# A change to a kernel

A Trainium2 kernel in Tile for eight cores. Each change is traced through the code before it is run; then its result is given, and at the end why.

## The inputs

From the reference program:

~~~python
D_MODEL = 1024
BATCH = 1
SEQ = 512
DEPTH = 1
S5_GROUPS = 16
S5_GROUP_DIM = 16
S5_WIDTH = S5_GROUPS * S5_GROUP_DIM
S5_STATE = 64
S5_DT_MIN = 1e-3
S5_DT_MAX = 1e-1
MLSTM_HEADS = 4
MLSTM_HEAD_DIM = 96
MLSTM_WIDTH = MLSTM_HEADS * MLSTM_HEAD_DIM
MLSTM_CHUNK = 128
CONV_WIDTH = 4
FOX_HEADS = 6
FOX_HEAD_DIM = 64
FOX_WIDTH = FOX_HEADS * FOX_HEAD_DIM
FOX_BLOCK = 128
N_BRANCHES = 3
FFN_HIDDEN = -(-8 * D_MODEL // (3 * 256)) * 256
EPS = 1e-6
IN_SIZES = (S5_WIDTH,
            MLSTM_WIDTH,
            MLSTM_WIDTH,
            MLSTM_WIDTH,
            MLSTM_HEADS,
            MLSTM_HEADS,
            FOX_WIDTH,
            FOX_WIDTH,
            FOX_WIDTH,
            FOX_HEADS,
            N_BRANCHES * D_MODEL)
N_IN = S5_WIDTH + 3 * MLSTM_WIDTH + 2 * MLSTM_HEADS + 3 * FOX_WIDTH + FOX_HEADS + N_BRANCHES * D_MODEL
kernel_name = 'hybrid_s5_mlstm_fox_adaln'
~~~

The reference program's inputs, by name, type and shape, before any split over the cores:

~~~text
x: bfloat16 [1, 512, 1024]
c: bfloat16 [1, 1024]
mod_w: bfloat16 [1, 1024, 6144]
mod_b: bfloat16 [1, 6144]
norm1_g: bfloat16 [1, 1024]
norm2_g: bfloat16 [1, 1024]
w_in: bfloat16 [1, 1024, 5646]
b_in: bfloat16 [1, 5646]
s5_a_re: bfloat16 [1, 16, 64]
s5_a_im: bfloat16 [1, 16, 64]
s5_log_dt: bfloat16 [1, 16]
s5_b_re: bfloat16 [1, 16, 64, 16]
s5_b_im: bfloat16 [1, 16, 64, 16]
s5_c_re: bfloat16 [1, 16, 16, 64]
s5_c_im: bfloat16 [1, 16, 16, 64]
s5_d: bfloat16 [1, 256]
s5_w_glu: bfloat16 [1, 256, 256]
mlstm_conv_w: bfloat16 [1, 4, 384]
mlstm_conv_b: bfloat16 [1, 384]
mlstm_wq: bfloat16 [1, 4, 96, 96]
mlstm_wk: bfloat16 [1, 4, 96, 96]
mlstm_norm_g: bfloat16 [1, 384]
w_up_s5: bfloat16 [1, 256, 1024]
w_up_mlstm: bfloat16 [1, 384, 1024]
w_up_fox: bfloat16 [1, 384, 1024]
w_out: bfloat16 [1, 1024, 1024]
ffn_w1: bfloat16 [1, 1024, 2816]
ffn_w3: bfloat16 [1, 1024, 2816]
ffn_w2: bfloat16 [1, 2816, 1024]
final_g: bfloat16 [1024]
~~~

## The kernel

This version passes the check below. Parts that the changes do not touch are left out, as marked.

~~~python
import math
import concourse.bass as bass
from concourse import mybir
from concourse.masks import make_identity
BF = mybir.dt.bfloat16
F32 = mybir.dt.float32
ALU = mybir.AluOpType
ACT = mybir.ActivationFunctionType
AX = mybir.AxisListType
G8 = [list(range(8))]
C8 = ("core_a", "core_b", "hbm")
EPS = 1e-6
NWARM = 7
O_QK, O_V, O_O, O_I, O_F = 256, 640, 1024, 1408, 1412
O_FQ, O_FF, O_G = 1416, 2568, 2574
NEG = -1.0e30
def input_shard_spec():
    return {
        "c": (None, C8),
        "mod_w": (None, C8, None),
        "w_up_s5": (None, None, C8),
        "w_up_mlstm": (None, None, C8),
# ... lines 23 to 36 left out
def kernel(tc, ins, outs):
    nc = tc.nc
    V, A, P, T, S = nc.vector, nc.scalar, nc.gpsimd, nc.tensor, nc.sync
# ... lines 40 to 46 left out
    def sb(shape, dt=F32, name=None, tag=None, bufs=1):
        cnt[0] += 1
        return pool.tile(shape, dt, name=f"{name}_{cnt[0]}", tag=tag or (f"a_{name}" if in_arm[0] else f"{name}_{cnt[0]}"), bufs=bufs)
    def ps(name="ps", tag="ps"):
        cnt[0] += 1
        return pp.tile([128, 512], F32, tag=tag, name=f"{name}_{cnt[0]}", bufs=5 if tag == "ps" else 3)
    def psb(name="psb"):
        cnt[0] += 1
        return pp.tile([128, 1024], BF, tag="ps", name=f"{name}_{cnt[0]}", bufs=5)
    def mm(o, l, r, start, stop):
        T.matmul(o, lhsT=l, rhs=r, start=start, stop=stop)
# ... lines 58 to 91 left out
    WHY = "the arm is only entered for these ranks"
    S.dma_start(out=cT[:], in_=ins["c"][0, :, None])
    S.dma_start(out=mw[:, 0:2048], in_=ins["mod_w"][0, :, 0:2048])
    for g in range(2):
        S.dma_start(out=cvL[64 * g:64 * g + 64, 2:3], in_=ins["s5_log_dt"][0:1, g:g + 1].broadcast_to([64, 1]))
    S.dma_start(out=cvL[:, 1:2], in_=ins["s5_a_im"][0].rearrange("g n -> (g n)")[:, None])
    S.dma_start(out=cvL[:, 0:1], in_=ins["s5_a_re"][0].rearrange("g n -> (g n)")[:, None])
# ... lines 99 to 102 left out
    def loads_rows():
        S.dma_start(out=rowsB[6:7, 0:32], in_=b_in[:, bass.ds(pid * 32, 32)])
        S.dma_start(out=rowsB[7:8, 0:32], in_=ins["s5_d"][:, :])
        S.dma_start(out=rowsB[0:3, :], in_=b_in[0, O_G:O_G + 3072].rearrange("(g n) -> g n", g=3)[:, bass.ds(pid * 128, 128)])
    def loads_mlstm(pm):
# ... lines 108 to 116 left out
        for i in range(1, 3):
            S.dma_start(out=wh[:, :, 96 * i:96 * i + 96], in_=w_in[:, :, bass.ds(pm * 96 + O_QK + 384 * i, 96)])
        S.dma_start(out=ngb[:], in_=ins["mlstm_norm_g"][0:1, bass.ds(pm * 96, 96)].broadcast_to([128, 96]))
        loads_rest()
    def loads_fox(pf, h2):
        for i in range(3):
            S.dma_start(out=wh[:, :, 128 * i:128 * i + 64], in_=w_in[:, :, bass.ds(pf * 64 + (O_FQ + 384 * i - 256), 64)])
            S.dma_start(out=wh[:, :, 128 * i + 64:128 * i + 128], in_=w_in[:, :, bass.ds(h2 * 64 + (O_FQ + 384 * i), 64)])
            if i == 0:
                S.dma_start(out=wif[:, :, 0:6], in_=w_in[:, :, O_FF:O_FF + 6])
                S.dma_start(out=brow[:, 0:1158], in_=b_in[:, O_FQ:O_G])
        loads_rows()
        loads_rest()
    def loads_rest():
# ... lines 131 to 152 left out
        for c in range(4):
            S.dma_start(out=fgb[32 * c:32 * c + 32, :], in_=ins["final_g"][None, 256 * c:256 * c + 256].broadcast_to([32, 256]))
    onesf = sb([128, 128], F32, "onesf")
    V.memset(onesf[:], 1.0)
    pre = sb([128, 1], F32, "pre")
    A.activation(pre[:], onesf[:, 0:1], ACT.Tanh)
    ident = sb([128, 128], BF, "ident")
    make_identity(nc, ident[:])
    onesb = sb([128, 128], BF, "onesb")
    V.memset(onesb[:], 1.0)
    mstrip = sb([128, 640], BF, "mstrip")
    V.memset(mstrip[:, 0:512], 0.0)
# ... lines 165 to 175 left out
    NA = 138
    Lc = sb([128, NA], F32, "Lc")
    P.iota(Lc[:, 0:5], pattern=[[1, 5]], base=0, channel_multiplier=0, allow_small_or_imprecise_dtypes=True)
    P.iota(Lc[:, 5:9], pattern=[[-1, 4]], base=3, channel_multiplier=0, allow_small_or_imprecise_dtypes=True)
    P.memset(Lc[:, 9:10], 0.5)
    P.iota(Lc[:, 10:138], pattern=[[1, 128]], base=0, channel_multiplier=0, allow_small_or_imprecise_dtypes=True)
    identf = sb([128, 128], F32, "identf")
    V.tensor_copy(identf[:], ident[:])
    R4 = sb([32, 4, 32], F32, "R4")
    V.tensor_copy(R4[:], identf[0:32, None, 0:32].broadcast_to([32, 4, 32]))
    bb = sb([128, 2, 32], F32, "bb")
    P.memset(bb[:], 0.0)
# ... lines 188 to 198 left out
    with nc.allow_low_precision("a 0/1 matrix"):
        V.tensor_reduce(out=E16[:], in_=ident[:].rearrange("p (r q) -> p q r", q=16), axis=AX.X, op=ALU.add)
    V.tensor_reduce(out=E32[:], in_=identf[:].rearrange("p (c q) -> p q c", q=32), axis=AX.X, op=ALU.add)
    E = sb([128, 2, 32], BF, "E")
# ... lines 203 to 205 left out
    G = sb([128, 4, 32], F32, "G")
    V.tensor_copy(G[:], E32[:, None, :].broadcast_to([128, 4, 32]))
    cc_ = sb([128, 1], F32, "cc")
    A.activation(cc_[:], cT[:], ACT.Tanh, scale=0.5)
    cfs = sb([128, 1], F32, "cfs")
    V.scalar_tensor_tensor(out=cfs[:], in0=cc_[:], scalar=1.0, in1=cT[:], op0=ALU.add, op1=ALU.mult)
    cf = sb([128, 2], BF, "cf")
    V.tensor_scalar(out=cf[:, 0:1], in0=cfs[:], scalar1=0.5, scalar2=None, op0=ALU.mult)
    V.scalar_tensor_tensor(out=cf[:, 1:2], in0=cfs[:], scalar=0.5, in1=cf[:, 0:1], op0=ALU.mult, op1=ALU.subtract)
    modc = sb([128, 48], F32, "modc")
    msa = sb([128, 16], F32, "msa")
    msb = sb([128, 32], F32, "msb")
    mra = sb([128, 8, 16], F32, "mra")
    mrb = sb([128, 8, 32], F32, "mrb")
    def mod_local(lo, hi, ms):
        n = hi - lo
        mp = ps("modps")
        for j in range(n):
            mm(mp[:, 2 * j:2 * j + 2], mw[:, 128 * (lo + j):128 * (lo + j) + 128], cf[:], True, True)
        V.tensor_reduce(out=ms[:], in_=mp[:, 0:2 * n].rearrange("p (n two) -> p n two", two=2), axis=AX.X, op=ALU.add)
    def mod_sum(lo, hi, mr):
        V.tensor_reduce(out=modc[:, lo:hi], in_=mr[:].rearrange("p r f -> p f r"), axis=AX.X, op=ALU.add)
        V.tensor_tensor(out=modc[:, lo:hi], in0=modc[:, lo:hi], in1=cvA[:, lo:hi], op=ALU.add)
    MAGIC = 1.5 * 2 ** 23
    dt_ = sb([128, 1], F32, "dt")
# ... lines 231 to 242 left out
    def turns(a, k, e):
        e.tensor_scalar(out=k, in0=a, scalar1=MAGIC, scalar2=None, op0=ALU.add)
        e.tensor_scalar(out=k, in0=k, scalar1=-MAGIC, scalar2=None, op0=ALU.add)
        e.tensor_tensor(out=a, in0=a, in1=k, op=ALU.subtract)
    V.tensor_tensor(out=xa[:], in0=cvS[:, 0:1], in1=dt_[:], op=ALU.mult)
    A.activation(mg[:], Lc[:, 0:10], ACT.Exp, scale=xa[:])
    A.activation(thx[:], xa[:], ACT.Tanh, scale=0.5)
    V.tensor_scalar(out=th_[:, 0:1], in0=cvS[:, 1:2], scalar1=dt_[:], scalar2=1 / (2 * math.pi), op0=ALU.mult, op1=ALU.mult)
    V.tensor_tensor(out=rden[:], in0=cvS[:, 0:1], in1=cvS[:, 0:1], op=ALU.mult)
    turns(th_[:, 0:1], kq1[:], V)
    mod_local(0, 16, msa)
    V.tensor_scalar(out=th_[:, 1:2], in0=th_[:, 0:1], scalar1=4.0, scalar2=None, op0=ALU.mult)
    turns(th_[:, 1:2], kq1[:], V)
    V.tensor_scalar(out=kq1[:], in0=cvS[:, 1:2], scalar1=cvS[:, 1:2], scalar2=rden[:], op0=ALU.mult, op1=ALU.add)
# ... lines 257 to 274 left out
    def norm1_consts():
        tp = psb("rowsAT")
        T.transpose(tp[:, 0:56], rowsA[0:56, :], ident[0:56, 0:56])
        V.tensor_copy(cvA[:], tp[:, 0:56])
        mod_sum(0, 16, mra)
        V.scalar_tensor_tensor(out=s1[:], in0=modc[:, 8:16], scalar=1.0, in1=cvA[:, 48:56], op0=ALU.add, op1=ALU.mult)
        V.tensor_copy(sh1[:, 0, :], modc[:, 0:8])
        V.tensor_tensor(out=sh1[:, 1, :], in0=modc[:, 0:8], in1=sh1[:, 0, :], op=ALU.subtract)
    for tb in range(4):
        A.activation(sqj[:], xt[:, tb, :], ACT.Square, accum_out=ssq[:, tb:tb + 1])
        tp = psb("xTp")
        for k in range(8):
            T.transpose(tp[:, 128 * k:128 * k + 128], xt[:, tb, 128 * k:128 * k + 128], ident[:])
        V.tensor_copy(xT[:, :, 128 * tb:128 * tb + 128], tp[:].rearrange("p (k t) -> p k t", k=8))
        if tb == 1:
# ... lines 290 to 292 left out
    for i in range(NWARM):
        mm(wu[:], ident[:], mw[:, 512 * (i % 4):512 * (i % 4) + 512], True, True)
    P.tensor_scalar(out=var[:], in0=ssq[:], scalar1=1.0 / 1024, scalar2=EPS, op0=ALU.mult, op1=ALU.add)
    P.tensor_tensor(out=rst[:], in0=var[:], in1=mhalf[:], op=ALU.pow)
    def bcast_cols(col, rows_=128, n=4):
        dg = sb([128, 4, 128], F32, "dg", "s_dg", 2)
        V.tensor_tensor(out=dg[:, 0:n, :], in0=identf[:, None, :].broadcast_to([128, n, 128]),
                        in1=col[:, :, None].broadcast_to([128, n, 128]), op=ALU.mult)
        bp = ps("bp")
        mm(bp[0:rows_, 0:128 * n], onesf[:, 0:rows_], dg[:, 0:n, :].rearrange("p t s -> p (t s)"), True, True)
        return bp
    rb1 = sb([128, 512], F32, "rb1")
    whs = sb([128, 8, 96], BF, "whs")
# ... lines 306 to 308 left out
    def make_rb1():
        bp = bcast_cols(rst[:])
        A.copy(rb1[:], bp[:])
    def xs_act():
        for k in (6, 7):
            A.activation(xs[:, k, :], xT[:, k, :], ACT.Copy, scale=s1[:, k:k + 1])
    def xs_dve(lo=0, hi=6):
        for k in range(lo, hi):
            V.tensor_scalar(out=xs[:, k, :], in0=xT[:, k, :], scalar1=s1[:, k:k + 1], scalar2=None, op0=ALU.mult)
    def rows_b():
        tp = psb("rowsBT")
        T.transpose(tp[:, 0:32], rowsB[:], ident[0:32, 0:32])
        V.tensor_copy(cv[:], tp[:, 0:32])
    def row_bias(o, n, nm):
        rp = ps("rp")
        for k in range(8):
            mm(rp[:, 0:n], sh1[:, 0, k:k + 1].broadcast_to([128, 128]), wh[:, k, o:o + n], k == 0, False)
        mm(rp[:, 0:n], onesb[0:1, :], browc[:, o:o + n], False, True)
        rw = sb([128, n], F32, nm)
        def out():
            V.tensor_copy(rw[:], rp[:, 0:n])
            return rw
        return out
    pw = sb([128, 2, 9], F32, "pw")
    Q = sb([128, 2, 5, 32], F32, "Q")
    X = sb([128, 2, 4, 32], BF, "X")
# ... lines 335 to 338 left out
    def bl(ap, n):
        return ap[:, :, None].broadcast_to([128, n, 32])
    def bf_(ap, n):
        return ap[:, None, :].broadcast_to([128, n, 32])
    def cmul(n, pr, pi, br, bi, outr, outi, nm, neg_i=False):
        ta = sb([128, n, 32], F32, "ta" + nm)
        tb_ = sb([128, n, 32], F32, "tb" + nm)
        P.tensor_tensor(out=ta[:], in0=bl(pr, n), in1=bf_(br, n), op=ALU.mult)
        P.tensor_tensor(out=tb_[:], in0=bl(pi, n), in1=bf_(bi, n), op=ALU.mult)
        P.tensor_tensor(out=outr, in0=ta[:], in1=tb_[:], op=ALU.subtract)
        P.tensor_tensor(out=ta[:], in0=bl(pr, n), in1=bf_(bi, n), op=ALU.mult)
        P.tensor_tensor(out=tb_[:], in0=bl(pi, n), in1=bf_(br, n), op=ALU.mult)
        P.tensor_tensor(out=ta[:] if neg_i else outi, in0=ta[:], in1=tb_[:], op=ALU.add)
        if neg_i:
            P.tensor_scalar(out=outi, in0=ta[:], scalar1=-1.0, scalar2=None, op0=ALU.mult)
    def s5_coef():
        P.tensor_tensor(out=pw[:], in0=sc[:, :, 0:9], in1=mg[:, None, 0:9].broadcast_to([128, 2, 9]), op=ALU.mult)
        sm = sb([128, 8], F32, "sm")
        are, aim, q_ = cvS[:, 0:1], cvS[:, 1:2], pw[:, 0, 1:2]
# ... lines 358 to 364 left out
        P.tensor_scalar(out=sm[:, 4:5], in0=q_, scalar1=are, scalar2=sm[:, 4:5], op0=ALU.mult, op1=ALU.subtract)
        P.tensor_tensor(out=sm[:, 3:5], in0=sm[:, 3:5], in1=rden[:].broadcast_to([128, 2]), op=ALU.mult)
        cr, ci = sm[:, 3:4], sm[:, 4:5]
        t1 = sb([128, 2, 16], F32, "t16a")
# ... lines 369 to 375 left out
    def s5_x():
        cmul(4, pw[:, 1, 5:9], pw[:, 0, 5:9], bb[:, 0, :], bb[:, 1, :], X[:, 0], X[:, 1], "x")
    def s5_ct():
        tp = psb("cTp")
        for i in range(2):
            T.transpose(tp[0:64, 32 * i:32 * i + 32], Cin[:, i, :], ident[0:32, 0:32])
        for g in range(2):
            V.tensor_copy(Ct[64 * g:64 * g + 64, :, 16 * g:16 * g + 16],
                          tp[0:64, 0:64].rearrange("p (i g q) -> p i g q", i=2, g=2)[:, :, g, :])
    dd = sb([32, 32], F32, "dd")
    def s5_q():
        cmul(5, pw[:, 1, 0:5], pw[:, 0, 0:5], Ct[:, 0, :], Ct[:, 1, :], Q[:, 0], Q[:, 1], "q", neg_i=True)
        for i in range(2):
            P.tensor_copy(Y1[:, i], Q[:, i, 1:5, :].rearrange("p l (g q) -> p g l q", g=2))
        P.tensor_scalar(out=dd[:], in0=identf[0:32, 0:32], scalar1=cv[0:32, 7:8], scalar2=None, op0=ALU.mult)
    def rbs_copy():
        for s in range(4):
            P.tensor_copy(rbs[32 * s:32 * s + 32, :], rb1[32 * s:32 * s + 32, :].rearrange("p (b s) -> p s b", s=4)[:, s, :])
    u4 = sb([128, 1], F32, "u4")
    def s5_mats():
        tp = psb("w1T")
        for i in range(2):
            T.transpose(tp[:, 128 * i:128 * i + 128], X[:, i].rearrange("p a b -> p (a b)"), ident[:])
        V.tensor_copy(W1[:].rearrange("p a b -> p (a b)"), tp[:, 0:256])
        kp = ps("kp")
        mm(kp[0:32, 0:128], bb[:, 0, :], Q[:, 0, 0:4, :].rearrange("p l q -> p (l q)"), True, False)
        mm(kp[0:32, 0:128], bb[:, 1, :], Q[:, 1, 0:4, :].rearrange("p l q -> p (l q)"), False, False)
        mm(kp[0:32, 0:32], identf[0:32, 0:32], dd[:], False, True)
        for s in range(4):
            V.tensor_copy(Tm[32 * s:32 * s + 32, :, s:4, :],
                          kp[0:32, 0:32 * (4 - s)].rearrange("p (l g q) -> p g l q", g=2, q=16))
    def s5_u_mm():
        up = ps("up")
        for s in range(4):
            for k in range(8):
                mm(up[32 * s:32 * s + 32, 0:128], ws5[:, k, :],
                   xs[:, k, :].rearrange("p (b s) -> p s b", s=4)[:, s, :], k == 0, k == 7)
        return up
    def s5_u_out(up):
# ... lines 415 to 418 left out
        V.tensor_tensor(out=ub[:], in0=ubp[0:32, 0:1], in1=cv[0:32, 6:7], op=ALU.add)
        mm(ubp[:, 1:2], R4[:].rearrange("p s c -> p (s c)"), ub[:], True, True)
        V.tensor_copy(u4[:], ubp[:, 1:2])
        U = sb([128, 128], BF, "U")
        uf = sb([128, 128], F32, "uf")
        V.tensor_tensor(out=uf[:], in0=up[:, 0:128], in1=rbs[:], op=ALU.mult)
        V.tensor_scalar(out=U[:], in0=uf[:], scalar1=u4[:], scalar2=None, op0=ALU.add)
        return U
    def s5_scan_a(U):
        vp = ps("vp")
        for i in range(2):
            mm(vp[:, 128 * i:128 * i + 128], W1[:, i, :], U[:], True, True)
        Cb = sc[:, 1:2, 10:138].broadcast_to([128, 2, 128])
        Sn = sc[:, 0, 10:138]
        v2 = vp[:, 0:256].rearrange("p (i b) -> p i b", i=2)
        r1 = sb([128, 2, 128], F32, "r1")
        r2 = sb([128, 2, 128], F32, "r2")
        V.tensor_tensor(out=r1[:], in0=v2, in1=Cb, op=ALU.mult)
        V.tensor_tensor(out=r2[:, 0, :], in0=vp[:, 128:256], in1=Sn, op=ALU.mult)
        V.scalar_tensor_tensor(out=r2[:, 1, :], in0=vp[:, 0:128], scalar=-1.0, in1=Sn, op0=ALU.mult, op1=ALU.mult)
        V.tensor_tensor(out=r1[:], in0=r1[:], in1=r2[:], op=ALU.add)
        return r1, r2
    def s5_scan_b(r1, r2):
        Cb = sc[:, 1:2, 10:138].broadcast_to([128, 2, 128])
        Sn = sc[:, 0, 10:138]
        st = sb([128, 2, 128], F32, "st")
        rho = mg[:, 4:5].broadcast_to([128, 128])
        for i in range(2):
            V.tensor_tensor_scan(out=st[:, i, :], data0=rho, data1=r1[:, i, :], initial=0.0, op0=ALU.mult, op1=ALU.add)
        V.tensor_tensor(out=r1[:], in0=st[:], in1=Cb, op=ALU.mult)
        V.scalar_tensor_tensor(out=r2[:, 0, :], in0=st[:, 1, :], scalar=-1.0, in1=Sn, op0=ALU.mult, op1=ALU.mult)
        V.tensor_tensor(out=r2[:, 1, :], in0=st[:, 0, :], in1=Sn, op=ALU.mult)
        Sb = sb([128, 2, 129], BF, "Sb")
        V.memset(Sb[:, :, 0:1], 0.0)
        V.tensor_tensor(out=Sb[:, :, 1:129], in0=r1[:], in1=r2[:], op=ALU.add)
        return Sb
    def s5_out(U, Sb):
        yp = ps("yp")
        mm(yp[:, 0:128], Tm[:].rearrange("p g l q -> p (g l q)"), U[:], True, False)
        mm(yp[:, 0:128], Y1[:, 0].rearrange("p g l q -> p (g l q)"), Sb[:, 0, 0:128], False, False)
        mm(yp[:, 0:128], Y1[:, 1].rearrange("p g l q -> p (g l q)"), Sb[:, 1, 0:128], False, True)
        ysq = sb([128, 128], F32, "ysq")
        A.activation(ysq[:], yp[:, 0:128], ACT.Square)
        V.tensor_scalar(out=ysq[:], in0=ysq[:], scalar1=0.044715, scalar2=1.0, op0=ALU.mult, op1=ALU.add)
        V.tensor_tensor(out=ysq[:], in0=ysq[:], in1=yp[:, 0:128], op=ALU.mult)
        yth = sb([128, 128], F32, "yth")
        A.activation(yth[:], ysq[:], ACT.Tanh, scale=math.sqrt(2 / math.pi))
        V.scalar_tensor_tensor(out=gy2[:], in0=yth[:], scalar=1.0, in1=yp[:, 0:128], op0=ALU.add, op1=ALU.mult)
# ... lines 467 to 470 left out
    def gate_bias():
        tp = psb("rowsNT")
        T.transpose(tp[:, 0:8], rowsN[:], ident[0:8, 0:8])
        V.tensor_copy(cvN[:], tp[:, 0:8])
        gb = ps("gb")
        for i in range(3):
            for k in range(8):
                mm(gb[:, i:i + 1], wg[:, k, i, :], sh1[:, 0, k:k + 1], k == 0, k == 7)
        V.tensor_tensor(out=gbh[:], in0=gb[:, 0:3], in1=cv[:, 0:3], op=ALU.add)
        V.tensor_scalar(out=gbh[:], in0=gbh[:], scalar1=0.5, scalar2=None, op0=ALU.mult)
    def gate_mm(i, lo=0, hi=8):
        if lo == 0:
            gps.append(ps("gp", "hold"))
        for k in range(lo, hi):
            mm(gps[i][:], wg[:, k, i, :], xs[:, k, :], k == 0, k == 7)
    def gate_out(i):
        gt = sb([128, 512], F32, "gtm", "s_gtm", 3)
        V.tensor_tensor(out=gt[:], in0=gps[i][:], in1=rb1[:], op=ALU.mult)
        A.activation(tg[:, i, :], gt[:], ACT.Tanh, bias=gbh[:, i:i + 1], scale=0.5)
    wgl = sb([128, 2, 2, 128], BF, "wgl")
    xmT = sb([128, 512], BF, "xmT")
    def up_prep():
        for g in range(2):
            for m in range(2):
                P.tensor_copy(wgl[:, g, m, :].rearrange("p (r q) -> p r q", q=16), wglu[:, g, :].rearrange("p (r m q) -> p m r q", m=2, q=16)[:, m])
        P.tensor_scalar(out=wus[:], in0=wus[:], scalar1=0.25, scalar2=None, op0=ALU.mult)
    def own_x():
        xmp = psb("xmp")
        for tb in range(4):
            T.transpose(xmp[:, 128 * tb:128 * tb + 128], xm[:, tb, :], ident[:])
        A.copy(xmT[:], xmp[:, 0:512])
    def cumsum(sp, nh):
        spc = sb([128, nh, 4], F32, "spc")
        V.memset(spc[:], 0.0)
        V.tensor_copy(spc[:, :, 1:2], sp[:, :, 0:1])
        V.tensor_tensor(out=spc[:, :, 2:3], in0=spc[:, :, 1:2], in1=sp[:, :, 1:2], op=ALU.add)
        V.tensor_tensor(out=spc[:, :, 3:4], in0=spc[:, :, 2:3], in1=sp[:, :, 2:3], op=ALU.add)
        cp = ps("cp")
        n = 4 * nh
        mm(cp[:, 0:n], triu[:], sp[:].rearrange("p h t -> p (h t)"), True, False)
        mm(cp[:, 0:n], onesf[:], spc[:].rearrange("p h t -> p (h t)"), False, True)
        cs = sb([128, nh, 4], F32, "cs")
        V.tensor_copy(cs[:].rearrange("p h t -> p (h t)"), cp[:, 0:n])
        return cs
    def pre_gates(o):
        rwf = row_bias(o, 2, "rwf")()
        fp = ps("fp")
        for tb in range(4):
            for k in range(8):
                mm(fp[:, 2 * tb:2 * tb + 2], xs[:, k, 128 * tb:128 * tb + 128], wh[:, k, o:o + 2], k == 0, k == 7)
        ff = sb([128, 2, 4], F32, "ff")
        return rwf, fp, ff
    def pre_gates_out(rwf, fp, ff):
        for h in range(2):
            V.tensor_tensor(out=ff[:, h, :], in0=fp[:, 0:8].rearrange("p (t h) -> p h t", h=2)[:, h, :], in1=rst[:], op=ALU.mult)
            V.tensor_scalar(out=ff[:, h, :], in0=ff[:, h, :], scalar1=rwf[:, h:h + 1], scalar2=None, op0=ALU.add)
    def mlstm():
# ... lines 528 to 530 left out
        V.memset(va[:, :, 96:97], 1.0)
        V.tensor_tensor(out=whs[:], in0=wh[:, :, 0:96], in1=s1[:, :, None].broadcast_to([128, 8, 96]), op=ALU.mult)
        zq = ps("zq", "hold")
        for k in range(8):
            mm(zq[0:96, :], whs[:, k, :], xT[:, k, :], k == 0, False)
        def w_lo(lo, hi):
            for k in range(lo, hi):
                V.scalar_tensor_tensor(out=wlo[:, k, :], in0=wh[:, k, 0:96], scalar=s1[:, k:k + 1], in1=whs[:, k, :], op0=ALU.mult, op1=ALU.subtract)
# ... lines 539 to 551 left out
        for t in range(4):
            P.tensor_scalar(out=dconv[0:96, t, :], in0=ident[0:96, 0:96], scalar1=cv[0:96, 9 + t:10 + t], scalar2=None, op0=ALU.mult)
        qb = sb([96, 1], F32, "qb")
        V.tensor_tensor(out=qb[:], in0=zb[0:96, 0:1], in1=cv[0:96, 8:9], op=ALU.add)
        zf = sb([96, 512], F32, "zf", "s_fs2", 3)
        V.tensor_tensor(out=zf[:], in0=zq[0:96, :], in1=rb1[0:96, :], op=ALU.mult)
# ... lines 558 to 560 left out
        tq = psb("tq")
        T.transpose(tq[0:96, 0:96], wq[:], ident[0:96, 0:96])
        T.transpose(tq[0:96, 96:192], wk[:], ident[0:96, 0:96])
        wqk = sb([96, 192], BF, "wqk")
        A.copy(wqk[:], tq[0:96, 0:192])
        pg = pre_gates(288)
        Bp = ps("Bp")
        mm(Bp[0:96, 0:96], wqk[:, 96:192], wqk[:, 0:96], True, True)
        V.scalar_tensor_tensor(out=xp[0:96, 1, 3:515], in0=zf[:], scalar=qb[:], in1=xp[0:96, 0, 3:515], op0=ALU.add, op1=ALU.subtract)
        pre_gates_out(*pg)
# ... lines 571 to 587 left out
        V.tensor_tensor(out=g[:], in0=ff[:, 0, :], in1=cs, op=ALU.add)
# ... lines 589 to 592 left out
        vof = sb([128, 4, 96], F32, "vof", "s_vof", 1)
        def vo_half(hf):
            vo = ps("vo")
            for t in range(2):
                tb = 2 * hf + t
                for k in range(8):
                    mm(vo[:, 192 * t:192 * t + 192], xs[:, k, 128 * tb:128 * tb + 128], wh[:, k, 96:288], k == 0, k == 7)
            return vo
        def vo_out(hf, vo, o):
            dst = vof if o else va
            for t in range(2):
                tb = 2 * hf + t
                V.scalar_tensor_tensor(out=dst[:, tb, 0:96], in0=vo[:, 192 * t + 96 * o:192 * t + 96 * o + 96], scalar=rst[:, tb:tb + 1],
                                       in1=rw[:, 96 * o:96 * o + 96], op0=ALU.mult, op1=ALU.add)
# ... lines 607 to 609 left out
        V.scalar_tensor_tensor(out=cxf[:], in0=cth[:], scalar=1.0, in1=cvp[0:96, :], op0=ALU.add, op1=ALU.mult)
        cx = sb([96, 2, 512], BF, "cx")
        A.copy(cx[:, 0, :], cxf[:])
        V.tensor_tensor(out=cx[:, 1, :], in0=cxf[:], in1=cx[:, 0, :], op=ALU.subtract)
        Mb = sb([128, 512], F32, "Mb", "s_cb", 2)
        V.tensor_tensor_scan(out=Mb[:], data0=zcol[:].broadcast_to([128, 512]), data1=gb[:], initial=0.0, op0=ALU.max, op1=ALU.max)
        rp = ps("rp")
        for n, (i, j) in enumerate(((0, 0), (1, 0), (0, 1))):
# ... lines 618 to 620 left out
        D = Df[:, 0:2048].rearrange("p (j t) -> p j t", j=4)
# ... lines 622 to 625 left out
        rr = sb([96, 2, 512], BF, "rr")
        A.copy(rr[:, 0, :], rp[0:96, :])
        V.tensor_tensor(out=rr[:, 1, :], in0=rp[0:96, :], in1=rr[:, 0, :], op=ALU.subtract)
        A.activation(Dd, dm[:], ACT.Exp, scale=-1.0)
# ... lines 630 to 633 left out
        for tb in range(4):
            mm(mp[:, tb:tb + 1], Mb[0:1, 128 * tb:128 * tb + 128], onesf[0:1, 0:1], True, True)
        fl = sb([128, 4], F32, "fl")
        V.tensor_tensor(out=fl[:], in0=cs, in1=mp[:, 0:4], op=ALU.subtract)
# ... lines 638 to 648 left out
        def s_block(i):
            sp_ = ps("sps")
            for j in range(i + 1):
                for n, (a, b) in enumerate(((0, 0), (1, 0), (0, 1))):
                    mm(sp_[:, 128 * j:128 * j + 128], rr[:, a, 128 * j:128 * j + 128], cx[:, b, 128 * i:128 * i + 128], n == 0, n == 2)
            V.tensor_tensor(out=pt[:, i, 0:i + 1, :], in0=sp_[:, 0:128 * (i + 1)].rearrange("p (j t) -> p j t", t=128),
                            in1=D[:, 0:i + 1, 128 * i:128 * i + 128], op=ALU.mult)
        def n_block(i):
            for j in range(i + 1):
                mm(n3[:, i, :], pt[:, i, j, :], va[:, j, :], j == 0, j == i)
            A.activation(sj[:], n3[:, i, 0:96], ACT.Square, accum_out=sq[:, i:i + 1])
        def norm():
            V.scalar_tensor_tensor(out=fl[:], in0=n3[:, :, 96], scalar=-1.0, in1=fl[:], op0=ALU.mult, op1=ALU.max)
            V.tensor_tensor(out=r[:], in0=n3[:, :, 96], in1=fl[:], op=ALU.max)
            V.reciprocal(r[:], r[:])
            V.tensor_tensor(out=c_[:], in0=r[:], in1=r[:], op=ALU.mult)
            V.tensor_tensor(out=c_[:], in0=c_[:], in1=sq[:], op=ALU.mult)
            V.tensor_scalar(out=c_[:], in0=c_[:], scalar1=1.0 / 96, scalar2=EPS, op0=ALU.mult, op1=ALU.add)
            P.tensor_tensor(out=c_[:], in0=c_[:], in1=mhalf[:], op=ALU.pow)
        def norm_b():
            V.scalar_tensor_tensor(out=c_[:], in0=c_[:], scalar=0.5, in1=r[:], op0=ALU.mult, op1=ALU.mult)
        def y_half(h):
            yp = psb("ypm")
            for i in (2 * h, 2 * h + 1):
                V.scalar_tensor_tensor(out=ys[:, i, :], in0=n3[:, i, 0:96], scalar=c_[:, i:i + 1], in1=go[:, i, :], op0=ALU.mult, op1=ALU.mult)
                T.transpose(yp[0:96, 128 * (i % 2):128 * (i % 2) + 128], ys[:, i, :], ident[:])
            A.copy(yt[0:96, 256 * h:256 * h + 256], yp[0:96, 0:256])
        rw = rwo()
        vo_out(0, vo0, 0)
# ... lines 678 to 696 left out
        U = s5_u_out(up)
# ... lines 698 to 713 left out
    def fox():
# ... lines 715 to 732 left out
        def qk_mm(i, zq):
            for k in range(8):
                mm(zq[:], wh[:, k, 128 * i:128 * i + 128], xs[:, k, :], k == 0, k == 7)
# ... lines 736 to 738 left out
        for i in range(2):
            for k in range(8):
                mm(zb[:, i:i + 1], wh[:, k, 128 * i:128 * i + 128], sh1[:, 0, k:k + 1], k == 0, False)
            mm(zb[:, i:i + 1], browc[:, 128 * i:128 * i + 128], onesb[0:1, 0:1], False, True)
        s5_coef()
        s5_x()
        qkb = sb([128, 2], F32, "qkb")
        V.tensor_scalar(out=qkb[:, 0:1], in0=zb[:, 0:1], scalar1=0.125, scalar2=None, op0=ALU.mult)
        V.tensor_copy(qkb[:, 1:2], zb[:, 1:2])
        qk = []
        def qk_out(i, zq):
            zf = sb([128, 512], F32, "fzf", "s_fs2", 3)
            V.tensor_tensor(out=zf[:], in0=zq[:], in1=rb1[:], op=ALU.mult)
            t = sb([128, 512], BF, "fqk", "s_fqk", 2)
            A.activation(t[:], zf[:], ACT.Identity, bias=qkb[:, i:i + 1], scale=0.125 if i == 0 else 1.0)
            qk.append(t)
        pg = pre_gates(384)
        pre_gates_out(*pg)
        sp = sb([128, 2, 4], F32, "sp")
        A.activation(sp[:], pg[2][:], ACT.Softplus, scale=-1.0)
        qk_out(0, zq0)
        qAB = sb([128, 2, 128], BF, "qAB")
        P.tensor_copy(qAB[64:128, 0, :], qk[0][64:128, bass.ds(par * 128, 128)])
        P.tensor_copy(qAB[64:128, 1, :], qk[0][64:128, bass.ds(384 - par * 128, 128)])
        zq1 = ps("zqk")
        qk_mm(1, zq1)
        cs = cumsum(sp, 2)
        rows_b()
        s5_ct()
        rbs_copy()
        s5_q()
        bps = [bcast_cols(cs[:, h, :]) for h in range(2)]
        qk_out(1, zq1)
        cbs = []
        for h in range(2):
            cb = sb([128, 512], F32, "cb", "s_cb", 2)
            A.copy(cb[:], bps[h][:])
            cbs.append(cb)
        ysb = sb([128, 4, 128], BF, "fys")
        V.memset(ysb[:], 0.0)
        units = [(0, 0), (1, 0), (1, 1), (2, 0), (3, 0), (3, 1)]
        st = {}
        def scores(i, h):
            n = 128 * (i + 1)
            sp = ps("fs")
            if h == 0:
                mm(sp[:, 0:n], qk[0][0:64, 128 * i:n], qk[1][0:64, 0:n], True, False)
                mm(sp[:, 128 * i:n], ident[:], maskn, False, True)
            else:
                mm(sp[:, 0:n], qAB[64:128, i // 2, :], qk[1][64:128, 0:n], True, False)
                mm(sp[:, 0:n], ident[:], mkA[:] if i == 1 else mkB[:], False, True)
            s2 = sb([128, 512], F32, "fs2", "s_fs2", 3)
            mx = sb([128, 1], F32, "fmx", "s_fmx", 6)
            V.tensor_tensor_reduce(out=s2[:, 0:n], in0=sp[:, 0:n], in1=cbs[h][:, 0:n], scale=1.0, scalar=-3.0e38,
                                   op0=ALU.add, op1=ALU.max, accum_out=mx[:])
            nm = sb([128, 1], F32, "fnm", "s_fnm", 6)
            V.tensor_scalar(out=nm[:], in0=mx[:], scalar1=-1.0, scalar2=None, op0=ALU.mult)
            pe = sb([128, 512], BF, "fpe", "s_fpe", 4)
            rs = sb([128, 1], F32, "frs", "s_frs", 6)
            A.activation(pe[:, 0:n], s2[:, 0:n], ACT.Exp, bias=nm[:], accum_out=rs[:])
            st[i, h] = (pe, rs)
        def weighted(i, h):
            n = 128 * (i + 1)
            pe, rs = st[i, h]
            tp = psb("fpt")
            for j in range(i + 1):
                T.transpose(tp[:, 128 * j:128 * j + 128], pe[:, 128 * j:128 * j + 128], ident[:])
            pT = sb([128, 512], BF, "fpT", "s_fpT", 2)
            A.copy(pT[:, 0:n], tp[:, 0:n])
            op = ps("fo")
            for j in range(i + 1):
                mm(op[:, 0:64], pT[:, 128 * j:128 * j + 128], va[:, j, 64 * h:64 * h + 64], j == 0, j == i)
            V.reciprocal(rs[:], rs[:])
            if h == 0:
                dst = ysb[:, i, 0:64]
            else:
                dst = ysb[:, bass.ds(par if i == 1 else 3 - par, 1), 64:128].rearrange("p o n -> p (o n)")
            V.tensor_scalar(out=dst, in0=op[:, 0:64], scalar1=rs[:], scalar2=None, op0=ALU.mult)
        def y_half(hf):
            yp = psb("ypf")
            for i in (2 * hf, 2 * hf + 1):
                T.transpose(yp[:, 128 * (i % 2):128 * (i % 2) + 128], ysb[:, i, :], ident[:])
            A.copy(yt[:, 256 * hf:256 * hf + 256], yp[:, 0:256])
        scores(*units[0])
        scores(*units[1])
        rwo = row_bias(256, 128, "rwv")
        va = sb([128, 4, 128], BF, "fva")
        vps = []
        for hf in range(2):
            vp = ps("fv")
            for t in range(2):
                tb = 2 * hf + t
                for k in range(8):
                    mm(vp[:, 128 * t:128 * t + 128], xs[:, k, 128 * tb:128 * tb + 128], wh[:, k, 256:384], k == 0, k == 7)
            vps.append(vp)
            if hf == 0:
                rw = rwo()
            for t in range(2):
                tb = 2 * hf + t
                V.scalar_tensor_tensor(out=va[:, tb, :], in0=vp[:, 128 * t:128 * t + 128], scalar=rst[:, tb:tb + 1], in1=rw[:], op0=ALU.mult, op1=ALU.add)
        scores(*units[2])
        gate_mm(0, 0, 4)
        weighted(*units[0])
        scores(*units[3])
        gate_mm(0, 4, 8)
        weighted(*units[1])
        scores(*units[4])
        gate_mm(1, 0, 4)
        weighted(*units[2])
        scores(*units[5])
        gate_mm(1, 4, 8)
        up_prep()
        y_half(0)
        up = s5_u_mm()
        weighted(*units[3])
        mod_local(16, 48, msb)
        gate_bias()
        weighted(*units[4])
        U = s5_u_out(up)
        weighted(*units[5])
        s5_mats()
        y_half(1)
        sa = s5_scan_a(U)
        gate_mm(2)
        Sb = s5_scan_b(*sa)
        gate_out(0)
        s5_out(U, Sb)
        own_x()
        gate_out(1)
        gate_out(2)
    in_arm[0] = True
    with tc.If(pid < 4) as cmp:
        mlstm()
        gps.clear()
    with cmp.Else():
        fox()
        gps.clear()
    in_arm[0] = False
    NS = 16
    ya = sb([128, 2, 8, 256], BF, "ya", "yabuf")
    ysr = sb([128, 8, 128], BF, "ysr")
    ma = sb([128, 2, 8, 256], BF, "ma", "xtbuf")
    xa1 = sb([128, 2, 8, 256], BF, "xa1", "hTbuf")
    ssr = sb([128, 2, 8, 2], F32, "ssr")
    rsv = sb([128, 4, 1024], BF, "rsv")
    of = sb([128, 2, 8, 256], BF, "of", "mwbuf")
    AG = "R p f -> S p R f"
    HB = [(0, 128), (128, 128), (256, 96)]
    with tc.collective(replica_groups=G8, shared_outs=[mrb[:], ysr[:], ya[:], ma[:], xa1[:], ssr[:], rsv[:], of[:]], sems=NS) as cc:
        sem = iter(cc.sems)
        def gather(dst, src, pat=AG, **kw):
            sm_ = next(sem)
            cc.remote_dma_broadcast_einops(dst, src, remote_sem=sm_, repeat=pat, **kw)
            return sm_
        def arrived(sm_, dst):
            cc.wait_inc(sm_, 16, acquire=[dst])
        m_b = gather(mrb[:], msb[:])
        m_y = [gather(ya[:, h], yt[:, 256 * h:256 * h + 256]) for h in range(2)]
        arrived(m_b, mrb[:])
        md = modc[:, 16:48]
        P.tensor_tensor(out=md, in0=mrb[:, 0], in1=cvA[:, 16:48], op=ALU.add)
        for r in range(1, 8):
            P.tensor_tensor(out=md, in0=md, in1=mrb[:, r], op=ALU.add)
        g1h = sb([128, 1], F32, "g1h")
        P.tensor_scalar(out=g1h[:], in0=modc[:, bass.ds(pid + 16, 1)], scalar1=0.5, scalar2=None, op0=ALU.mult)
        s2c = sb([128, 8], F32, "s2c")
        P.tensor_scalar(out=s2c[:], in0=modc[:, 32:40], scalar1=1.0, scalar2=None, op0=ALU.add)
        P.tensor_tensor(out=s2c[:], in0=s2c[:], in1=cvN[:], op=ALU.mult)
        sh2 = sb([128, 8], BF, "sh2")
        P.tensor_copy(sh2[:], modc[:, 24:32])
        m_s = gather(ysr[:], gy2[:], "R (a p) b -> S (R p) a b", sizes={"p": 16})
        arrived(m_y[0], ya[:, 0])
        arrived(m_y[1], ya[:, 1])
        arrived(m_s, ysr[:])
        yo = sb([128, 2, 512], BF, "yo")
        mgd = sb([128, 512], BF, "mgd")
        m_m = []
        mts = []
        def up_heads(h):
            a12 = ps("a12")
            for r in range(4):
                mm(a12[:, 0:256], wum[:, r, :], ya[0:96, h, r, :], r == 0, r == 3)
            for r in range(4):
                mm(a12[:, 256:512], wuf[:, r, :], ya[:, h, 4 + r, :], r == 0, r == 3)
            return a12
        def up_heads_out(h, a12):
            hs = slice(256 * h, 256 * h + 256)
            mt = sb([128, 512], F32, "mt", "s_gtm", 3)
            for i in range(2):
                V.scalar_tensor_tensor(out=mt[:, 256 * i:256 * i + 256], in0=tg[:, 1 + i, hs], scalar=1.0, in1=a12[:, 256 * i:256 * i + 256], op0=ALU.add, op1=ALU.mult)
            V.tensor_tensor(out=mt[:, 0:256], in0=mt[:, 0:256], in1=mt[:, 256:512], op=ALU.add)
            mts.append(mt)
        fb = sb([128, 6], F32, "fb")
        V.memset(fb[:], 0.0)
        def ffn_bias():
            bp = ps("ffb")
            for wi, w in enumerate((w1, w3)):
                for b, (o, n) in enumerate(HB):
                    for k in range(8):
                        mm(bp[0:n, 3 * wi + b:3 * wi + b + 1], w[:, k, o:o + n], sh2[:, k:k + 1], k == 0, k == 7)
            V.tensor_copy(fb[:, 0:2], bp[:, 0:2])
            V.tensor_copy(fb[:, 3:5], bp[:, 3:5])
            V.tensor_copy(fb[0:96, 2:3], bp[0:96, 2:3])
            V.tensor_copy(fb[0:96, 5:6], bp[0:96, 5:6])
        def scale_w(w, e, lo, hi):
            for k in range(lo, hi):
                if e is A:
                    A.activation(w[:, k, :], w[:, k, :], ACT.Copy, scale=s2c[:, k:k + 1])
                else:
                    V.tensor_scalar(out=w[:, k, :], in0=w[:, k, :], scalar1=s2c[:, k:k + 1], scalar2=None, op0=ALU.mult)
        g2b = sb([128, 1024], BF, "g2b")
        def make_g2b():
            for hf in range(2):
                dg = sb([128, 4, 128], BF, "dgb", "dgb", 2)
                V.tensor_tensor(out=dg[:], in0=ident[:, None, :].broadcast_to([128, 4, 128]),
                                in1=modc[:, 40 + 4 * hf:44 + 4 * hf, None].broadcast_to([128, 4, 128]), op=ALU.mult)
                bp = ps("g2p")
                mm(bp[:], onesb[:], dg[:].rearrange("p t s -> p (t s)"), True, True)
                A.copy(g2b[:, 512 * hf:512 * hf + 512], bp[:])
        def scale_w2(i):
            n = 128 if i < 2 else 96
            V.tensor_tensor(out=w2[0:n, i, :], in0=w2[0:n, i, :], in1=g2b[0:n, :], op=ALU.mult)
        a12 = up_heads(0)
        up_heads_out(0, a12)
        for m in range(2):
            gp = ps("glu")
            for g in range(2):
                mm(gp[:], wgl[:, g, m, :], ysr[:, 4 * g:4 * g + 4, :].rearrange("p a b -> p (a b)"), g == 0, g == 1)
            gt = sb([128, 512], BF, "gt", "gt", 2)
            A.activation(gt[:], gp[:], ACT.Tanh, scale=0.25)
            V.scalar_tensor_tensor(out=yo[:, m, :].rearrange("p (b t) -> p t b", t=4), in0=gt[:].rearrange("p (t b) -> p t b", t=4),
                                   scalar=1.0, in1=ysr[:, 4 * m:4 * m + 4, :], op0=ALU.add, op1=ALU.mult)
        pre2 = sb([128, 1], F32, "pre2")
        A.activation(pre2[:], zcol[:], ACT.Silu)
        a12 = up_heads(1)
        for h in range(2):
            hs = slice(256 * h, 256 * h + 256)
            a0 = ps("a0")
            for g in range(2):
                mm(a0[:, 0:256], wus[:, g, :], yo[:, g, hs], g == 0, g == 1)
            if h == 1:
                up_heads_out(1, a12)
            mt = sb([128, 512], F32, "mt", "s_gtm", 3)
            V.scalar_tensor_tensor(out=mt[:, 0:256], in0=tg[:, 0, hs], scalar=1.0, in1=a0[:, 0:256], op0=ALU.add, op1=ALU.mult)
            V.tensor_tensor(out=mgd[:, hs], in0=mts[h][:, 0:256], in1=mt[:, 0:256], op=ALU.add)
            m_m.append(gather(ma[:, h], mgd[:, hs]))
        ffn_bias()
        x1 = sb([128, 512], BF, "x1")
        ss1 = sb([128, 4], F32, "ss1")
        m_x, m_q = [], []
        def w_out(h):
            hs = slice(256 * h, 256 * h + 256)
            arrived(m_m[h], ma[:, h])
            xp1 = ps("x1p")
            for r in range(8):
                mm(xp1[:, 0:256], wo[:, r, :], ma[:, h, r, :], r == 0, r == 7)
            for t in range(2):
                V.scalar_tensor_tensor(out=x1[:, 256 * h + 128 * t:256 * h + 128 * t + 128].rearrange("p (r q) -> p r q", q=16),
                                       in0=xp1[:, 0:256].rearrange("p (r t q) -> p r t q", t=2, q=16)[:, :, t, :], scalar=g1h[:],
                                       in1=xmT[:, hs].rearrange("p (r t q) -> p r t q", t=2, q=16)[:, :, t, :], op0=ALU.mult, op1=ALU.add)
            m_x.append(gather(xa1[:, h], x1[:, hs]))
        def x1_sq(h):
            hs = slice(256 * h, 256 * h + 256)
            sq1 = sb([128, 256], BF, "sq1", "sq1", 2)
            A.activation(sq1[:], x1[:, hs], ACT.Square)
            sp1 = ps("sq1p")
            for t in range(2):
                mm(sp1[:, t:t + 1], sq1[:, 128 * t:128 * t + 128], onesb[:, 0:1], True, True)
            V.tensor_copy(ss1[:, 2 * h:2 * h + 2], sp1[:, 0:2])
            m_q.append(gather(ssr[:, h], ss1[:, 2 * h:2 * h + 2]))
        scale_w(w1, V, 0, 4)
        scale_w(w3, A, 0, 4)
        w_out(0)
        scale_w(w1, V, 4, 8)
        w_out(1)
        x1_sq(0)
        scale_w(w3, A, 4, 6)
        scale_w(w3, V, 6, 8)
        x1_sq(1)
        hid = sb([128, 3, 512], BF, "hid", "s_D")
        part = sb([128, 4, 1024], BF, "part", "yabuf")
        m_r = []
        xs_ = []
        r2s, rbs2, x1ms = [], [], []
        def ffn_pre(h):
            arrived(m_x[h], xa1[:, h])
            arrived(m_q[h], ssr[:, h])
            r2 = sb([128, 2], F32, "r2c", "r2c", 2)
            V.tensor_reduce(out=r2[:], in_=ssr[:, h].rearrange("p r f -> p f r"), axis=AX.X, op=ALU.add)
            V.tensor_scalar(out=r2[:], in0=r2[:], scalar1=1.0 / 1024, scalar2=EPS, op0=ALU.mult, op1=ALU.add)
            P.tensor_tensor(out=r2[:], in0=r2[:], in1=mhalf[:, 0:2], op=ALU.pow)
            rb = sb([128, 256], F32, "rb", "rb", 2)
            x1m = sb([128, 8, 32], BF, "x1m", "x1m", 2)
            P.tensor_copy(x1m[:].rearrange("p k (t q) -> p k t q", t=2),
                          xa1[:, h].rearrange("p k (t r q) -> p k t r q", t=2, q=16)[:, :, :, bass.ds(pid, 1), :].rearrange("p k t o q -> p k t (o q)"))
            r2s.append(r2)
            rbs2.append(rb)
            x1ms.append(x1m)
        def ffn_rb(h):
            bp = bcast_cols(r2s[h][:], 128, 2)
            A.copy(rbs2[h][:], bp[:, 0:256])
        def ffn_up(h):
            hs = slice(256 * h, 256 * h + 256)
            rb, x1m = rbs2[h], x1ms[h]
            for b, (o, n) in enumerate(HB):
                p1 = ps("f1")
                p3 = ps("f3", "hold")
                for k in range(8):
                    mm(p1[0:n, 0:256], w1[:, k, o:o + n], xa1[:, h, k, :], k == 0, k == 7)
                for k in range(8):
                    mm(p3[0:n, 0:256], w3[:, k, o:o + n], xa1[:, h, k, :], k == 0, k == 7)
                if h == 0 and b == 0:
                    ffn_rb(0)
                    ffn_pre(1)
                if h == 0 and b == 1:
                    ffn_rb(1)
                    scale_w2(2)
                a1_ = sb([128, 512], F32, "fa1", "s_gtm", 3)
                V.tensor_tensor(out=a1_[0:n, 0:256], in0=p1[0:n, 0:256], in1=rb[0:n, :], op=ALU.mult)
                sl = sb([128, 256], BF, "fsl", "fsl", 2)
                A.activation(sl[0:n, :], a1_[0:n, 0:256], ACT.Silu, bias=fb[0:n, b:b + 1])
                V.tensor_tensor(out=a1_[0:n, 256:512], in0=p3[0:n, 0:256], in1=rb[0:n, :], op=ALU.mult)
                V.scalar_tensor_tensor(out=hid[0:n, b, hs], in0=a1_[0:n, 256:512], scalar=fb[0:n, 3 + b:4 + b], in1=sl[0:n, :], op0=ALU.add, op1=ALU.mult)
            xs = ps("xs", "hold")
            for c in range(4):
                for kk in range(2):
                    mm(xs[32 * c:32 * c + 32, 128 * kk:128 * kk + 128], x1m[:, 2 * c + kk, :], ident[:], kk == 0, False)
            xs_.append(xs)
        def ffn_down(h):
            for t in range(2):
                tb = 2 * h + t
                for hf in range(2):
                    dp = ps("dn")
                    for b, (o, n) in enumerate(HB):
                        mm(dp[:], hid[0:n, b, 128 * tb:128 * tb + 128], w2[0:n, b, 512 * hf:512 * hf + 512], b == 0, b == 2)
                    if hf == 0:
                        A.copy(part[:, tb, 0:512], dp[:])
                    else:
                        V.tensor_copy(part[:, tb, 512:1024], dp[:])
                sm_ = next(sem)
                cc.remote_dma_broadcast_einops(rsv[:, tb, :], part[:, tb, :], remote_sem=sm_,
                                               rearrange="R (S q) f -> S (R q) f", sizes={"q": 16})
                m_r.append(sm_)
        def final_norm(h):
            xs = xs_[h]
            for t in range(2):
                tb = 2 * h + t
                arrived(m_r[tb], rsv[:, tb, :])
                for c in range(4):
                    mm(xs[32 * c:32 * c + 32, 0:256], E[:, t, :], rsv[:, tb, 256 * c:256 * c + 256], False, t == 1)
            fj = sb([128, 256], BF, "fj")
            fs = sb([128, 2], F32, "fs", "fs", 2)
            A.activation(fj[:], xs[:, 0:256], ACT.Square, accum_out=fs[:, 0:1])
            gp = ps("gs")
            mm(gp[:, 0:1], G[:].rearrange("p c q -> p (c q)"), fs[:, 0:1], True, True)
            V.tensor_scalar(out=fs[:, 1:2], in0=gp[:, 0:1], scalar1=1.0 / 1024, scalar2=EPS, op0=ALU.mult, op1=ALU.add)
            P.tensor_tensor(out=fs[:, 1:2], in0=fs[:, 1:2], in1=mhalf[:, 0:1], op=ALU.pow)
            yf = sb([128, 256], BF, "yf", "yf", 2)
            V.scalar_tensor_tensor(out=yf[:], in0=xs[:, 0:256], scalar=fs[:, 1:2], in1=fgb[:], op0=ALU.mult, op1=ALU.mult)
            sm_ = gather(of[:, h], yf[:])
            arrived(sm_, of[:, h])
            for c in range(4):
                S.dma_start(out=out[0, 256 * h:256 * h + 256, 256 * c:256 * c + 256].rearrange("(r q) n -> q r n", r=8),
                            in_=of[32 * c:32 * c + 32, h])
        ffn_pre(0)
        make_g2b()
        scale_w2(0)
        scale_w2(1)
        ffn_up(0)
        ffn_down(0)
        ffn_up(1)
        final_norm(0)
        ffn_down(1)
        final_norm(1)
    es.close()
~~~

## The check

Each version is built for the chip and then run in the instruction-level simulator with its race detector on. The run must end, and the outputs must be finite and agree with the reference within bounds. A version can fail by a data race, a semaphore race, a deadlock, NaN or inf, wrong values, a read of memory that it has not written, or a refusal by the build. The simulator fills memory that was never written with NaN and refuses most reads of bytes that still belong to an earlier tile. Tile gives a tile its slot at its first write; tiles of one tag take their slots in the order in which the code first writes them, while other ready work may be reordered; a deadlock over slots is found when the kernel is built.

## Change 1, to the kernel above

~~~diff
--- before.py
+++ after.py
@@ -947,14 +947,16 @@
                 else:
                     V.tensor_scalar(out=w[:, k, :], in0=w[:, k, :], scalar1=s2c[:, k:k + 1], scalar2=None, op0=ALU.mult)
         g2b = sb([128, 1024], BF, "g2b")
-        def make_g2b():
-            for hf in range(2):
-                dg = sb([128, 4, 128], BF, "dgb", "dgb", 2)
-                V.tensor_tensor(out=dg[:], in0=ident[:, None, :].broadcast_to([128, 4, 128]),
-                                in1=modc[:, 40 + 4 * hf:44 + 4 * hf, None].broadcast_to([128, 4, 128]), op=ALU.mult)
-                bp = ps("g2p")
-                mm(bp[:], onesb[:], dg[:].rearrange("p t s -> p (t s)"), True, True)
-                A.copy(g2b[:, 512 * hf:512 * hf + 512], bp[:])
+        dgs = []
+        def g2_diag(hf):
+            dg = sb([128, 4, 128], BF, "dgb", "dgb", 2)
+            V.tensor_tensor(out=dg[:], in0=ident[:, None, :].broadcast_to([128, 4, 128]),
+                            in1=modc[:, 40 + 4 * hf:44 + 4 * hf, None].broadcast_to([128, 4, 128]), op=ALU.mult)
+            dgs.append(dg)
+        def make_g2b(hf):
+            bp = ps("g2p")
+            mm(bp[:], onesb[:], dgs[hf][:].rearrange("p t s -> p (t s)"), True, True)
+            A.copy(g2b[:, 512 * hf:512 * hf + 512], bp[:])
         def scale_w2(i):
             n = 128 if i < 2 else 96
             V.tensor_tensor(out=w2[0:n, i, :], in0=w2[0:n, i, :], in1=g2b[0:n, :], op=ALU.mult)
@@ -1008,6 +1010,8 @@
             m_q.append(gather(ssr[:, h], ss1[:, 2 * h:2 * h + 2]))
         scale_w(w1, V, 0, 4)
         scale_w(w3, A, 0, 4)
+        g2_diag(0)
+        g2_diag(1)
         w_out(0)
         scale_w(w1, V, 4, 8)
         w_out(1)
@@ -1049,16 +1053,21 @@
                     mm(p3[0:n, 0:256], w3[:, k, o:o + n], xa1[:, h, k, :], k == 0, k == 7)
                 if h == 0 and b == 0:
                     ffn_rb(0)
+                    make_g2b(0)
                     ffn_pre(1)
                 if h == 0 and b == 1:
+                    make_g2b(1)
                     ffn_rb(1)
-                    scale_w2(2)
+                if h == 0 and b == 2:
+                    scale_w2(1)
                 a1_ = sb([128, 512], F32, "fa1", "s_gtm", 3)
                 V.tensor_tensor(out=a1_[0:n, 0:256], in0=p1[0:n, 0:256], in1=rb[0:n, :], op=ALU.mult)
                 sl = sb([128, 256], BF, "fsl", "fsl", 2)
                 A.activation(sl[0:n, :], a1_[0:n, 0:256], ACT.Silu, bias=fb[0:n, b:b + 1])
                 V.tensor_tensor(out=a1_[0:n, 256:512], in0=p3[0:n, 0:256], in1=rb[0:n, :], op=ALU.mult)
                 V.scalar_tensor_tensor(out=hid[0:n, b, hs], in0=a1_[0:n, 256:512], scalar=fb[0:n, 3 + b:4 + b], in1=sl[0:n, :], op0=ALU.add, op1=ALU.mult)
+                if h == 0 and b > 0:
+                    scale_w2(2 * b - 2)
             xs = ps("xs", "hold")
             for c in range(4):
                 for kk in range(2):
@@ -1101,9 +1110,6 @@
                 S.dma_start(out=out[0, 256 * h:256 * h + 256, 256 * c:256 * c + 256].rearrange("(r q) n -> q r n", r=8),
                             in_=of[32 * c:32 * c + 32, h])
         ffn_pre(0)
-        make_g2b()
-        scale_w2(0)
-        scale_w2(1)
         ffn_up(0)
         ffn_down(0)
         ffn_up(1)
~~~

### Trace

1. The diff, hunk by hunk.
 - Hunk 1 splits `make_g2b` into `g2_diag(hf)` (Vector, tag `dgb`, 2 slots, appended to `dgs`) and `make_g2b(hf)` (one `g2p` bank from tag `ps`, one matmul, one `A.copy` into `g2b` half `hf`).
 - Hunk 2 calls `g2_diag(0)`, `g2_diag(1)` after `scale_w(w3, A, 0, 4)`, before `w_out(0)`.
 - Hunk 3 puts `make_g2b(0)` at h=0, b=0, `make_g2b(1)` at h=0, b=1, and spreads `scale_w2` over b=1 and b=2.
 - Hunk 4 removes the block `make_g2b()`, `scale_w2(0)`, `scale_w2(1)` ahead of `ffn_up(0)`.
 - No semaphore, shape or DMA is altered.

2. Names. `dgs = []` is set up in hunk 1. The calls in hunk 2 fill indices 0 and 1 in order, and `dgs[hf][:]` is read only inside `ffn_up`, called later. `g2b`, `ident`, `onesb` and `modc` keep their names. Each `make_g2b` call carries an argument and no argument-free call is left.

3. Who writes what `g2_diag` reads? It reads `modc[:, 40:44]` for hf=0 and `modc[:, 44:48]` for hf=1. These lie in `md = modc[:, 16:48]`, written by `P.tensor_tensor(out=md, in0=mrb[:, 0], ...)` and seven additions for r=1..7, after `arrived(m_b, mrb[:])`. `s2c`, which `scale_w` reads before hunk 2, is derived from the same `modc`. The accesses are ordinary tile accesses of Pool and Vector, so the semaphores for them are generated. The move is earlier in the code but still after the writer.

4. Slots of `dgb`. The tag has `bufs` 2. The first writes are `g2_diag(0)` and `g2_diag(1)`, one slot each; both stay live until the matmuls of `make_g2b(0)` and `make_g2b(1)`. A third `dgb` tile would have to wait, so is there one? `bcast_cols` uses tag `s_dg`, and no other line names `dgb`. Two tiles in two slots never wait. Each is 4·128·2 = 1024 bytes per partition, the same as in the old code, so space does not grow.

5. Operands. `V.tensor_tensor` takes `ident` and `modc`, both in SBUF and both starting at partition 0, so the different-quadrant hazard the Trainium skill describes for Vector does not arise. The matmul has a 128-column `onesb` stationary and 512 moving bf16 columns into a float32 bank of 512 values, which is exactly the one-bank limit the skill gives. `A.copy` reads PSUM and writes SBUF, legal for ScalarE.

6. Coverage of `g2b` and `w2`, run by hand for h=0.
 - b=0: `make_g2b(0)` writes `g2b[:, 0:512]`. No `scale_w2`, since `b > 0` is false and the b==2 test is false.
 - b=1: `make_g2b(1)` writes `g2b[:, 512:1024]`. After `hid` for b=1, `scale_w2(2 * 1 - 2)` = `scale_w2(0)`.
 - b=2: `scale_w2(1)` ahead of `a1_`; after `hid`, `scale_w2(2 * 2 - 2)` = `scale_w2(2)`, with n=96.
 - h=1: every condition has `h == 0`, so none runs.
 Each of the indices 0, 1, 2 is scaled once. The earliest reader of `g2b`, `scale_w2(0)`, reads all 1024 columns and comes after both copies in the code, so its dependency covers both. No NaN column can be read.

7. Does a reader of `w2` come too early? Apart from `scale_w2` itself, which scales it in place, only `ffn_down` reads it: `w2[0:n, b, 512 * hf:512 * hf + 512]`. `ffn_down(0)` is called after `ffn_up(0)` returns, so after `scale_w2(2)`. The matmuls on PE depend on the Vector writes through tile tracking. The load of `w2` is in omitted lines, but its scaling only moved later, so an order that held against the load is still recorded as a true dependency.

8. `ps` slots, 5 banks. First writes in `ffn_up(0)`: p1(b0), bp of `ffn_rb(0)`, g2p(0), p1(b1), g2p(1), bp of `ffn_rb(1)`, p1(b2). Taking the banks as a ring, bp of `ffn_rb(1)`, sixth, needs the first, p1(b0), freed. That release is `V.tensor_tensor(out=a1_..., in0=p1..., in1=rb...)`, which needs `rb` from `A.copy(rbs2[0]...)`, which needs bp(0), already in a bank. Nothing there waits on `ffn_rb(1)`. The seventh, p1(b2), needs bp(0), freed by that same copy. The g2p banks are freed by an `A.copy` that depends only on their matmuls and on nothing later.

9. Can the Vector queue hold that release up? Before the a1_ of b0 come the dg multiply of `ffn_rb(0)` and the reduce and scale of `ffn_pre(1)`, which waits on `arrived(m_q[1], ssr[:, 1])`. The gathers m_x[1] and m_q[1] were issued in `w_out(1)` and `x1_sq(1)`, ahead of `ffn_up` on every core, and no peer's send needs this core's `ffn_up`. So the wait ends. ScalarE order at b=0 is rb copy, g2b copy, then Silu; at b=1 it is g2b copy, rb(1) copy, Silu. The rb(1) copy depends on `r2s[1]`, appended by `ffn_pre(1)` at b=0, so the Python index exists and the chain points only backwards.

10. `hold` slots, 3 banks. For h=0 there are p3 three times and then `xs`; the fourth needs p3(b0) freed by its Vector multiply. For h=1 `xs_[0]` stays in one bank until `final_norm(0)`, and three p3 tiles plus the second `xs` pass through the other two. The new tiles carry tag `ps` and leave this count alone. `s_gtm` still sees one tile per b, and `scale_w2` allocates none.

11. Removed waits. The removed block gave PE a matmul and Vector two scalings before `ffn_up(0)`. Does `ffn_up` lean on them as an order? Its p1 reads `w1` and `xa1`, the latter acquired in `arrived(m_x[h], xa1[:, h])`, kept in `ffn_pre(0)`; `w1` and `w3` are ordered by their own `scale_w` writes. Nothing else used the block as a fence.

12. Bank conflicts. Each `g2p` is a tile of its own bank with PE as writer and ScalarE as reader; the copy waits for the matmul and the next owner waits for the release. Its single matmul has start True, so old accumulate bits in the bank are cleared.

13. Weighing. No fault was found. The riskiest new access is `scale_w2(0)` reading all of `g2b` at b=1, closed by `make_g2b(1)` at the head of the same trip. The next is the sixth `ps` tile, closed by the release of p1(b0), which depends only on earlier work. The forecast is that the version passes.

Verdict before the run: it passes the check (chance of passing: 93 in 100).

### Result

The version passed the check.

## Why change 1 passed

A near version read memory that it had not written, or went out of bounds:

~~~text
concourse.bass_interp.WorkerFailure: Worker process crashed during simulation: 1 (exit code 1), 2 (exit code 1), 3 (exit code 1), 5 (exit code 1), 6 (exit code 1), 7 (exit code 1)
Worker 1 raised RuntimeError: Attempt to read data for sbuf tensor g2b_327_1664 (id: 241) accessed memory that's partially uninitialized
(The other workers' errors are in this exception's `raised`, and on stderr.)
~~~

From that version to this one:

~~~diff
--- before.py
+++ after.py
@@ -1059,4 +1059,6 @@
                     make_g2b(1)
                     ffn_rb(1)
+                if h == 0 and b == 2:
+                    scale_w2(1)
                 a1_ = sb([128, 512], F32, "fa1", "s_gtm", 3)
                 V.tensor_tensor(out=a1_[0:n, 0:256], in0=p1[0:n, 0:256], in1=rb[0:n, :], op=ALU.mult)
@@ -1065,6 +1067,6 @@
                 V.tensor_tensor(out=a1_[0:n, 256:512], in0=p3[0:n, 0:256], in1=rb[0:n, :], op=ALU.mult)
                 V.scalar_tensor_tensor(out=hid[0:n, b, hs], in0=a1_[0:n, 256:512], scalar=fb[0:n, 3 + b:4 + b], in1=sl[0:n, :], op0=ALU.add, op1=ALU.mult)
-                if h == 0:
-                    scale_w2(b)
+                if h == 0 and b > 0:
+                    scale_w2(2 * b - 2)
             xs = ps("xs", "hold")
             for c in range(4):
~~~

The place that could break is the first `scale_w2` call. It reads `g2b[0:n, :]`, all 1024 columns, while each `make_g2b(hf)` now writes only 512 of them. `make_g2b(0)` stands at b = 0 and `make_g2b(1)` at b = 1. In the passing version `if h == 0 and b > 0:` with `scale_w2(2 * b - 2)` gives `scale_w2(0)` at the end of trip b = 1, after both halves have been written, and `scale_w2(2)` at the end of b = 2. `scale_w2(1)` comes from the line under `if h == 0 and b == 2:`. Each of the three indices is scaled once, before `ffn_down(0)` reads `w2`.

The near version had `if h == 0:` with `scale_w2(b)`. At b = 0 it multiplied `w2[:, 0, :]` by `g2b` while columns 512 to 1023 were unwritten. The message says just that: reading `g2b_327_1664` "accessed memory that's partially uninitialized". The rule is the checker's and comes from the message: a Vector read of SBUF bytes never written is refused. On a chip, by the code, that read would take leftover SBUF bytes into `w2` (not run). Tile's dependencies cannot help, since the missing write comes later in the code.

The trace in hindsight. The forecast was right. Step 6 decided it: it ran b = 0, 1 and 2, found `make_g2b(1)` ahead of the first `scale_w2`, and counted each index once; the near version's message confirms that this was the danger. One false step, without effect: step 11 says the removed block "gave PE a matmul and Vector two scalings"; the old `for hf in range(2):` gave two matmuls, two diagonal multiplies on Vector and two `A.copy`, besides the two scalings. Step 7 leaned on the left-out load of `w2`, and step 8 on taking the `ps` banks as a ring. The pass settles the slot doubts of steps 8 to 10 for the build and simulator; on a chip, not run.

To carry over. When one producer is split into parts that are called at different loop trips, list which columns each part writes and check, trip by trip, that the first consumer reading the whole width comes after the last part.
